# A change to a kernel

A Trainium2 kernel in raw Bass. Each change is traced through the code before it is run; then its result is given, and at the end why.

## The inputs

From the reference program:

~~~python
D_MODEL = 2048
BATCH = 1
SEQ = 512
DEPTH = 2
DEC_BATCH = 8
DEC_SEQ = 1
PAST_LEN = 2048
PAGE_SIZE = 128
GROUP_W = D_MODEL // 4
MIX_W = 4 * GROUP_W
A_HEADS = 4
A_HD = GROUP_W // A_HEADS
IDX_HEADS = 8
IDX_DIM = 64
TOPK_MAX = 256
Q_BLOCK = 128
R_HEADS = 4
R_DV = GROUP_W // R_HEADS
R_DK = R_DV // 2
R_QK = R_HEADS * R_DK
ROPE_BASE = 10000.0
M_HEADS = 4
M_DV = GROUP_W // M_HEADS
M_DK = M_DV // 2
M_QK = M_HEADS * M_DK
CONV_W = 4
G_HEADS = 4
G_DV = GROUP_W // G_HEADS
G_DK = G_DV // 2
G_QK = G_HEADS * G_DK
G_LOWRANK = 16
G_TAU = 16.0
CHUNK = 128
PLE_DIM = 256
EPS = 1e-6
N_IN = sum(w for _, w in IN_SPLITS)
kernel_name = 'hybrid_dsa_retention_mlstm_gla_step'
take_rows = jax.vmap(lambda a, i: a[i])
~~~

The reference program's inputs, by name, type and shape:

~~~text
x_prompt: float32 [1, 512, 2048]
x_sample: float32 [8, 1, 2048]
cache_k: float32 [2, 160, 128, 4, 128]
cache_v: float32 [2, 160, 128, 4, 128]
cache_kidx: float32 [2, 160, 128, 64]
page_table: int32 [8, 16]
state_ret: float32 [2, 8, 4, 64, 128]
state_mlstm_c: float32 [2, 8, 4, 128, 64]
state_mlstm_n: float32 [2, 8, 4, 64]
state_mlstm_m: float32 [2, 8, 4]
state_mlstm_conv: float32 [2, 8, 3, 512]
state_gla: float32 [2, 8, 4, 64, 128]
p_prompt: float32 [2, 1, 512, 256]
p_sample: float32 [2, 8, 1, 256]
norm_g: float32 [2, 2048]
w_in: float32 [2, 2048, 7776]
conv_w: float32 [2, 4, 512]
conv_b: float32 [2, 512]
m_igate_b: float32 [2, 4]
m_fgate_b: float32 [2, 4]
gla_wg2: float32 [2, 16, 256]
gla_bg2: float32 [2, 256]
ret_norm_g: float32 [2, 512]
mlstm_norm_g: float32 [2, 512]
gla_norm_g: float32 [2, 512]
w_out: float32 [2, 2048, 2048]
ple_w: float32 [2, 256, 2048]
ple_gate_w: float32 [2, 2048, 2048]
final_g: float32 [2048]
~~~

## The kernel

This version passes the check below. Parts that the changes do not touch are left out, as marked.

~~~python
import math
from contextlib import ExitStack
import concourse.bass as bass
import numpy as np
from concourse import mybir
from concourse.alu_op_type import AluOpType as ALU
F32 = mybir.dt.float32
F32R = mybir.dt.float32r
I32 = mybir.dt.int32
U32 = mybir.dt.uint32
ACT = mybir.ActivationFunctionType
AX = mybir.AxisListType
P = 128
D = 2048
KB = D // P
T = 512
B = 8
N = T + B
HALF = N // 2
TH, BH = T // 2, B // 2
DEPTH = 2
H = 4
GW = 512
DK, DV = 64, 128
C = 128
NCH = T // C
PLE = 256
PAGES, PAGE = 16, 128
PAST = PAGES * PAGE
POOL = 160
TOPK_P = 128
TOPK_S = 256
IH, ID = 8, 64
EPS = 1e-6
NEG = -1e30
# ... lines 36 to 40 left out
ROWS, _r = {}, 0
for _n in ("a_iq", "a_ik", "gates", "a_q", "a_k", "a_v", "a_z", "r_q", "r_k", "r_v", "r_z",
           "m_q", "m_k", "m_v", "m_z", "m_o", "g_q", "g_k", "g_v", "g_z"):
    ROWS[_n] = _r
    _r += {"a_ik": P, "gates": P}.get(_n, dict(SPLITS).get(_n, 0))
NU = _r
TI = NU // P
TO = D // P
GATE_ROW = {"g_lr": 0, "m_i": 32, "m_f": 64, "a_iw": 96}
assert TI % 2 == 0 and TO % 2 == 0
TILES = TI + 2 * TO + 2
KH = KB // 2
IN_ITEMS = 2 * TI
# ... lines 54 to 64 stand in the diff
for _c in range(T // C):
    PLAN += [(f"M{_c}.in", 1), (f"M{_c}.more", 0), (f"M{_c}.out", 1)]
PLAN += [("Ms.num", 2), ("Ms.normed", 0), ("in end", IN_ITEMS), ("G.logit", 2)]
for _c in range(T // C):
    PLAN += [(f"G{_c}.ready", 1), (f"G{_c}.in", 1), (f"G{_c}.out", 1)]
PLAN += [("Gs.state", 1), ("Gs.normed", 0), ("out end", TO)]
# ... lines 71 to 80 stand in the diff
        US[_n] = _r
        _w = 1 if _n in ("a_ik", "gates") else 4
# ... lines 83 to 107 left out
def tables():
    f = np.float32
    def table(where, width, **parts):
# ... lines 111 to 121 left out
    con = table(CON, NCON, ident=np.eye(P), ones=np.ones((P, P)), tri=q >= s, pen=np.where(q <= s, 0, NEG),
                gam=np.exp(g), expand=np.repeat(np.eye(B), H, 1), starts=np.tile(np.arange(PAGES) * PAGE, (P, 1)),
                delta=np.tile((np.arange(P)[:, None] // PAGES == np.arange(B)), (1, IH)) * (IH ** -0.5 * ID ** -0.5))
# ... lines 125 to 134 left out
    def step(self, name):
        if self.known:
            assert self.order[self.n % len(self.order)] == name, (name, self.order[self.n % len(self.order)])
        elif name not in self.order:
            self.order.append(name)
        self.n += 1
        return 1
    def at(self, layer, name):
        return layer * len(self.order) + (self.order.index(name) + 1 if self.known else 1)
def trunk(nc, ins, outs, order):
    known = bool(order)
    with ExitStack() as ctx:
        def sb(name, shape, dt=F32):
            return ctx.enter_context(nc.sbuf_tensor(name, shape, dt))
        def sem(name):
            return ctx.enter_context(nc.semaphore(name))
# ... lines 151 to 161 left out
        gat = sb("gat", [P, 2, HALF])
        ut = sb("ut", [P, TI, 2, BH])
        vn, att, on, tA, tB = (sb(x, [P, 512]) for x in ("vn", "att", "on", "tA", "tB"))
        kn, qi = sb("kn", [P, 256]), sb("qi", [P, 256])
        st = [sb(f"st{x}", [P, 4 * DV]) for x in "rmg"]
        nst = sb("nst", [P, H])
        gr = sb("gr", [P, 2, 2, HALF])
        ik = gr[:, 0]
        gcs = sb("gcs", [P, 24])
# ... lines 171 to 176 left out
        pg = sb("pg", [P, 8], I32)
        sm = sb("sm", [P, 48])
        eps = sb("eps", [P, 1])
        gp = [ctx.enter_context(nc.psum_tensor(f"gp{s}", [P, 2, 512], F32)) for s in range(2)]
        pA, pB, pC, pD = (ctx.enter_context(nc.psum_tensor(x, [P, 512], F32)) for x in ("pA", "pB", "pC", "pD"))
        def cn(name, rows=P):
            lo, hi = CON[name]
            return con[0:rows, lo:hi]
# ... lines 185 to 187 left out
        def flat(i, width=2048, rows=P):
            return slot[i][0:rows].rearrange("p a j t -> p (a j t)")[:, 0:width]
        ident = cn("ident")
        wide = lambda i: slot[i].rearrange("p a j t -> p a (j t)")
# ... lines 192 to 199 left out
        o32 = att[0:H * B, 3 * DK:3 * DK + DV]
# ... lines 201 to 212 stand in the diff
        q4, k4, v4 = (st[0][0:H * B, P * i:P * i + P] for i in range(3))
        logits = st[1][0:H * B, 0:TOPK_S + 1]
# ... lines 215 to 222 left out
        def bcast(ap, axis, shape):
            return ap.unsqueeze(axis).to_broadcast(shape)
# ... lines 225 to 228 left out
        emptied = [sem(f"tile_emptied{q}") for q in range(2)]
        stored = [sem(f"u_stored{s}") for s in range(2)]
        sig_done = [sem(f"gate_sigmoid{s}") for s in range(2)]
        s_in, s_par, s_y = sem("inputs_landed"), sem("params_landed"), sem("y_stored")
        s_ple = sem("ple_landed")
        eps_set, zeroed = sem("eps_set"), sem("zeroed")
        pe_done, act_done, dve_done = sem("pe_steps_done"), sem("act_steps_done"), sem("dve_steps_done")
        pe_at, act_at, dve_at = (Steps(order.setdefault(x, []), known) for x in ("pe", "act", "dve"))
        pe_done_last, act_done_last, dve_done_last = sem("pe_last_steps"), sem("act_last_steps"), sem("dve_last_steps")
        pe_last, act_last, dve_last = (Steps(order.setdefault(x, []), known) for x in ("pe_last", "act_last", "dve_last"))
# ... lines 239 to 246 stand in the diff
        ret_stored, ret_sample_stored, mix_stored = sem("ret_stored"), sem("ret_sample_stored"), sem("mix_stored")
        mlstm_conv_stored, mlstm_stored, mlstm_sample_stored = (sem(x) for x in (
            "mlstm_conv_stored", "mlstm_stored", "mlstm_sample_stored"))
        mlstm_kq_stored, mlstm_gates_stored = sem("mlstm_kq_stored"), sem("mlstm_gates_stored")
        gla_stored, gla_sample_stored, scores_stored = sem("gla_stored"), sem("gla_sample_stored"), sem("scores_stored")
        rows_stored = [sem(f"rows{i}_stored") for i in range(2)]
        NROWS = [(len(US_GROUPS) + 1) // 2, len(US_GROUPS) // 2]
# ... lines 254 to 269 left out
            def upto(self, point):
                end = min(PLAN_END[point] + self.shift, self.limit)
                if end > self.pos:
                    run(self.eng, self.pos, end, self.serve(self.L))
                    self.pos = end
# ... lines 275 to 279 left out
        u, usr, mix = outs["u"], ins["usr"], ins["mix"]
        u_tiles = lambda L, name, n: u[L * TI + ROWS[name] // P:L * TI + ROWS[name] // P + n].rearrange("a p n -> p a n")
        def u_stored(eng, L, tiles=TI):
            for q in range(2):
                eng.wait_ge(stored[q], 16 * (L * (TI // 2) + (tiles + 1 - q) // 2) + 16)
        @block.sync
# ... lines 286 to 291 stand in the diff
                if multiplied:
# ... lines 293 to 307 left out
            ahead = Window(sp, serve, 4, 2 * FREE_TILES + 4, IN_ITEMS + TO + 2)
# ... lines 309 to 319 left out
                sp.dma_start(slot[0][:].rearrange("p a j t -> p a (j t)"), u_tiles(L, "r_q", 4)).then_inc(ret_landed, 16)
# ... lines 321 to 324 left out
                sp.dma_start(slot[2][:].rearrange("p a j t -> p a (j t)"), u_tiles(L, "r_v", 4)).then_inc(ret_landed, 16)
# ... lines 326 to 344 left out
                    sp.dma_start(wide(0)[:, :, 3 + TH * half:3 + TH * half + TH], u_tiles(L, "m_q", 4)[:, :, HALF * half:HALF * half + TH]).then_inc(mlstm_landed, 16)
# ... lines 346 to 386 left out
            def gla(L):
                u_stored(sp, L)
                sp.wait_ge(dve_done, dve_at.at(L, "Ms.gated"))
                for i, name in ((0, "g_q"), (1, "g_v"), (2, "g_z")):
                    sp.dma_start(wide(i), u_tiles(L, name, 4)).then_inc(gla_landed, 16)
                ahead.upto("G3.out")
                sp.wait_ge(dve_done, dve_at.at(L, "G3.gated"))
                sp.dma_start(flat(4), ins["s_gla"][L]).then_inc(gla_state_landed, 16)
                rows_of_v(L, gla_state_landed, "g_v", 5)
                store_state(L, gla_stored, "gla_p", st[2])
                ahead.upto("Gs.state")
# ... lines 398 to 437 stand in the diff
                sp.wait_ge(mix_stored, 16 * (MIXES * L + 1))
# ... lines 439 to 441 left out
            def rows(L, *groups):
                for g in groups:
                    sp.wait_ge(act_done, act_at.at(L, f"rows{g}"))
                    lo, n = US_START[g], len(US_GROUPS[g]) * P
                    sp.dma_start(usr[L, :, lo:lo + n], (tA, tB)[g % 2][0:B, 0:n]).then_inc(rows_stored[g % 2], 16)
            for t in range(2):
                w_in_tile(0, t)
            for L in range(DEPTH):
                if L:
                    sp.wait_ge(dve_done, dve_at.at(L - 1, "h_gated"))
                sp.dma_start(par[:, :], ins["par"][L]).then_inc(s_par, 16)
                with sp.Fori(2, FREE_TILES + 2) as t:
# ... lines 454 to 460 stand in the diff
                rows(L, 6)
                mlstm(L)
                rows(L, 7)
                gla(L)
                sp.wait_ge(dve_done, dve_at.at(L, "Gs.gated"))
                sp.wait_ge(gla_sample_stored, 16 * (L + 1))
                sp.dma_start(slot[5][:, 0:2], ins["p"][L]).then_inc(s_ple, 16)
# ... lines 468 to 489 left out
        def _(pool):
# ... lines 491 to 500 left out
                return lambda p, o, within_in: cut_low(o % 2, p * 2 + (L * TILES + o // 2))
# ... lines 502 to 516 stand in the diff
                for n in range(16):
                    if n % 4 == 0:
                        pool.wait_ge(dve_done, dve_at.at(L, f"As.k{n // 4}"))
                    gather(values_gathered[n // 4], L, gathered(n), ins["cache_v"], rowi[:, n % 2 * B + n // 2:n % 2 * B + n // 2 + 1])
# ... lines 521 to 526 stand in the diff
                cuts.begin(L)
                dsa(L)
# ... lines 529 to 536 left out
        def _(act):
# ... lines 538 to 560 left out
            cuts = Window(act, serve, 2, 2 * FREE_TILES + 2, IN_ITEMS + TO + 2)
# ... lines 562 to 566 left out
            def rows(L, *groups):
                for g in groups:
                    n = len(US_GROUPS[g]) * P
                    act.wait_ge(pe_done, pe_at.at(L, f"rows{g}"))
                    if L or g >= 2:
                        act.wait_ge(rows_stored[g % 2], 16 * (L * NROWS[g % 2] + g // 2))
                    act.activation((tA, tB)[g % 2][0:B, 0:n], (pA, pB)[g % 2][0:B, 0:n], ACT.Copy).then_inc(act_done, act_at.step(f"rows{g}"))
# ... lines 574 to 621 left out
            def gla(L):
# ... lines 623 to 629 left out
                for c in range(NCH):
# ... lines 631 to 646 left out
                    act.activation(vn[:, :], pA[:, :], ACT.Copy).then_inc(act_done, act_at.step(f"G{c}.kv"))
# ... lines 648 to 650 left out
                for k in range(2):
                    last = act.activation(kn[:, B * k:B * k + B].rearrange("p (j b) -> p j b", j=2), slot[3][:, k, :, TH:HALF], ACT.Exp)
                last.then_inc(act_done, act_at.step("Gs.ea"))
# ... lines 654 to 659 stand in the diff
                for c in range(NCH):
                    act.wait_ge(pe_done, pe_at.at(L, f"A.v{c}"))
                    act.activation(vT(c), (pA, pB)[c % 2][:, :], ACT.Copy).then_inc(act_done, act_at.step(f"A.v{c}"))
                act.activation(slot[3], slot[3], ACT.Silu)
                act.wait_ge(rows_stored[0], 16 * (NROWS[0] * L + 3))
                act.wait_ge(rows_stored[1], 16 * (NROWS[1] * L + 2))
                for c in range(NCH):
# ... lines 667 to 688 left out
                    exp(3)
# ... lines 690 to 707 stand in the diff
            for L in range(DEPTH):
# ... lines 709 to 719 left out
                with act.Fori(0, FREE_TILES // 2) as p:
                    for q in range(2):
                        for s in range(2):
# ... lines 723 to 729 stand in the diff
                rows(L, 6)
# ... lines 731 to 734 left out
                for s in range(2):
                    act.wait_ge(consumed[s], L * TILES + TI + 1)
# ... lines 737 to 762 left out
                def gates(p, cuts=2):
# ... lines 764 to 783 left out
        @block.tensor
# ... lines 785 to 791 stand in the diff
                for k in range(KH):
# ... lines 793 to 813 left out
            tiles = Window(pe, serve, 0, 2 * FREE_TILES)
# ... lines 815 to 820 left out
            def turn_heads(L, tag, n=H, rows=P):
                pe.wait_ge(dve_done, dve_at.at(L, tag + ".normed"))
                for a in range(n):
                    last = pe.transpose(pC[:, a * P:a * P + rows], on[0:rows, a * DV:a * DV + DV], ident[0:rows, 0:rows])
# ... lines 825 to 831 stand in the diff
                    last.then_inc(pe_done, pe_at.step(f"rows{g}"))
            def head_rows(head):
                return slice((head % 2) * DK, (head % 2) * DK + DK)
            def retention(L):
                tiles.upto("R.load")
                pe.wait_ge(ret_landed, 16 * 8 * (L + 1))
                pe.wait_ge(dve_done, dve_at.at(L, "R.rope"))
# ... lines 839 to 937 left out
            def gla(L):
# ... lines 939 to 945 left out
                for c in range(NCH):
# ... lines 947 to 965 left out
                    recurrent_out(L, f"G{c}", st[2])
# ... lines 967 to 974 stand in the diff
                    pe.transpose(pC[:, c * P:c * P + P], gat[:, j, x], ident)
# ... lines 976 to 986 left out
                for c in range(NCH):
# ... lines 988 to 995 left out
                    for a in range(H + 1):
# ... lines 997 to 1006 left out
                        if a:
# ... lines 1008 to 1011 left out
                            last.then_inc(pe_done, pe_at.step(f"A{c}.pt{b}"))
                            pe.wait_ge(act_done, act_at.at(L, f"A{c}.pt{b}"))
                            for k in range(c + 1):
# ... lines 1015 to 1051 stand in the diff
                    last = pe.transpose(pA[0:H * B, x * P:x * P + P], lg[:, x * H * B:x * H * B + H * B], ident)
                last.then_inc(pe_done, pe_at.step("As.lt"))
# ... lines 1054 to 1069 left out
            for L in range(DEPTH):
                sumsq(pe_done, pe_at, act_done, act_at, L)
                pe.wait_ge(dve_done, dve_at.at(L, "in.low"))
                with pe.Fori(0, FREE_TILES // 2) as p:
# ... lines 1074 to 1080 stand in the diff
                retention(L)
                pe.wait_ge(dve_done, dve_at.at(L, "Rs.gated"))
                tiles.upto("M.tiles")
                rows(L, 6)
                mlstm(L)
                pe.wait_ge(dve_done, dve_at.at(L, "Ms.gated"))
                tiles.upto("in end")
# ... lines 1088 to 1112 left out
                pe.wait_ge(dve_done, dve_at.at(L, "gate.low"))
                with pe.Fori(0, TO // 2) as p:
                    for q in range(2):
                        pe.wait_ge(emptied[q], p + (L * EMPTIED + EMPTIED - TO // 2 + 1))
                        for s in range(2):
                            half_tile(q, s, p * 2 + (L * TILES + GATE_USE + q), KH * s, s == 0, s == 1)
# ... lines 1119 to 1125 stand in the diff
                    t = p * 4 + (o - IN_ITEMS)
                    dve.wait_ge(consumed[o % 2], use + 2)
                    hk = h[:, t:t + 1] if isinstance(t, int) else h[:, bass.ds(t, 1)]
                    dve.tensor_tensor(hk, hk, gp[o % 2][:, :, 0:HALF].unsqueeze(1), ALU.add).then_inc(emptied[o % 2], 1)
                return add
            adds = Window(dve, serve, -1, IN_ITEMS)
            def low(L, tag, blocks, step):
# ... lines 1133 to 1229 left out
            def mlstm(L):
# ... lines 1231 to 1246 left out
                t0 = ROWS["m_q"] // P
# ... lines 1248 to 1362 left out
            def gla(L):
# ... lines 1364 to 1422 left out
                for k in range(2):
                    dve.tensor_tensor(sv[:, :, k], sv[:, :, k], bcast(kn[:, B * k:B * k + B], 2, [P, B, DV]), ALU.mult)
# ... lines 1425 to 1433 stand in the diff
                dve.tensor_copy(iwt, pC[:, :].rearrange("p (c r) -> p c r", c=NCH)[:, :, GATE_ROW["a_iw"]:GATE_ROW["a_iw"] + IH]).then_inc(dve_done, dve_at.step("A.iw"))
                dve.wait_ge(act_done, act_at.at(L, "A.v3"))
                for c in range(NCH):
# ... lines 1437 to 1449 left out
                        dve.tensor_tensor(score[:, C * c:w], score[:, C * c:w], cn("pen"), ALU.add)
# ... lines 1451 to 1470 left out
                    pen = penal[:, 0:w] if c else cn("pen")
# ... lines 1472 to 1481 left out
                    def share(a):
# ... lines 1483 to 1486 left out
                        dve.tensor_scalar(p, p, sm[:, 12 + a:13 + a], None, ALU.mult).then_inc(dve_done, dve_at.step(f"A{c}.p{a}"))
                    for f, a in ((top, 0), (top, 1), (share, 0), (share, 1), (top, 2), (top, 3), (share, 2), (share, 3)):
                        f(a)
                    dve.wait_ge(pe_done, pe_at.at(L, f"A{c}.pv3"))
# ... lines 1491 to 1566 stand in the diff
                dve.tensor_reduce(sm[0:H * B, 0:1], st[0][0:H * B, 384:512], AX.X, ALU.add)
                dve.wait_ge(q_landed, 16 * 8 * (L + 1))
# ... lines 1569 to 1580 left out
                pen = tB[0:H * B, 0:TOPK_S + 1]
# ... lines 1582 to 1598 left out
                for j in range(2):
                    z = slot[3][:, :, j, TH:HALF]
# ... lines 1601 to 1606 stand in the diff
                dve.drain()
                for k in range(KB):
                    dve.scalar_tensor_tensor(sl[:, k], h[:, k], pr("norm", k, k + 1), ub[0][:, :, :], ALU.mult, ALU.mult).then_inc(dve_done, dve_at.step(f"scaled{k}"))
# ... lines 1610 to 1615 stand in the diff
                low(L, "out", out_blocks, "out.low")
# ... lines 1617 to 1655 left out
def lay_out(a):
    con, rtab, mtab = tables()
    off, at = {}, 0
# ... lines 1659 to 1671 left out
    def put(name, x, rows=P):
        par[:, :rows, PAR[name][0]:PAR[name][1]] = x.reshape(DEPTH, rows, -1)
    tiles = lambda x: x.reshape(DEPTH, -1, P).transpose(0, 2, 1)
# ... lines 1675 to 1685 left out
    rows = lambda p, s: np.concatenate([p.reshape(T, -1), s.reshape(B, -1)])
    conv = a["state_mlstm_conv"].reshape(DEPTH, B, 3, 4, P).transpose(0, 4, 3, 2, 1)
    pt = a["page_table"]
# ... lines 1689 to 1714 left out
SCRATCH = {"mix": (P, 8, N), "usr": (DEPTH, B, NUS), "kq": (DEPTH, B, 512), "gsc": (DEPTH, 3, H, B), "scores": (DEPTH, P, P)}
# ... lines 1716 to 1718 left out
    def rows(name, width):
        t = np.stack([token_major(u[i, ROWS[name]:ROWS[name] + width].reshape(-1, P if width >= P else width, 2, HALF)) for i in range(DEPTH)])
        return t[:, :T], t[:, T:]
# ... lines 1722 to 1739 left out
def program(arrays, order, nc):
    ins = {k: nc.dram_tensor(f"in_{k}", v.shape, mybir.dt.from_np(v.dtype), kind="ExternalInput").ap()
           for k, v in arrays.items()}
    ins |= {k: nc.dram_tensor(f"tmp_{k}", v, F32, kind="Internal").ap() for k, v in SCRATCH.items()}
    outs = {k: nc.dram_tensor(f"out_{k}", v, F32, kind="ExternalOutput").ap() for k, v in OUTS.items()}
# ... lines 1745 to 1755 left out
~~~

## The check

Each version is built for the chip and then run in the instruction-level simulator with its race detector on. The run must end, and the outputs must be finite and agree with the reference within bounds. A version can fail by a data race, a semaphore race, a deadlock, NaN or inf, wrong values, a read of memory that it has not written, or a refusal by the build. The simulator fills memory that was never written with NaN and refuses most reads of bytes that still belong to an earlier tile.

## Change 1, to the kernel above

~~~diff
--- before.py
+++ after.py
@@ -54,11 +54,12 @@
 PLE_USE = (IN_ITEMS + TO) // 2
 GATE_USE = PLE_USE + 2 + TO // 2
 EMPTIED = TI // 2 + TO // 2 + 1 + TO // 2 + TO // 2
-FREE_TILES = ROWS["r_q"] // P
-PLAN = [("in", 0), ("A.load", 2)]
+GROUP_TILES = {"A": ROWS["r_q"] // P, "R": ROWS["m_q"] // P, "M": ROWS["g_q"] // P}
+FREE_TILES = ROWS["a_q"] // P
+PLAN = [("in", 2), ("As.scores", 0), ("As.idx", 44), ("A.load", 2)]
 for _c in range(T // C):
     PLAN += ([(f"A{_c}.chosen", 1 + _c)] if _c else []) + [(f"A{_c}.b", 1)]
-PLAN += [("As.scores", 1), ("As.idx", 36), ("As.rows", 6), ("As.lt", 1), ("As.pt", 1), ("R.load", 4)]
+PLAN += [("As.rows", 6), ("As.lt", 1), ("As.pt", 1), ("R.load", 4)]
 for _c in range(T // C):
     PLAN += [(f"R{_c}.in", 1), (f"R{_c}.out", 1)]
 PLAN += [("Rs.state", 1), ("Rs.normed", 0), ("M.tiles", 0), ("M.kq", 4)]
@@ -71,10 +72,10 @@
 PLAN_END, _at = {}, 2 * FREE_TILES
 for _name, _n in PLAN:
     _at = min(_at + _n, IN_ITEMS + (TO if _name[0] == "G" else 0)) if _name != "out end" else IN_ITEMS + TO + 1
-    _at = max(_at, {"As.pt": 2 * ROWS["m_q"] // P, "M.tiles": 2 * ROWS["g_q"] // P}.get(_name, 0))
+    _at = max(_at, {"As.idx": 2 * GROUP_TILES["A"] + 1, "As.pt": 2 * GROUP_TILES["R"], "M.tiles": 2 * GROUP_TILES["M"]}.get(_name, 0))
     PLAN_END[_name] = _at
 US, US_GROUPS, US_START, _r = {}, [], [], 0
-for _names in (("a_q",), ("a_k",), ("a_v",), ("a_iq",), ("a_ik", "gates"), ("r_v",), ("m_o",), ("g_v",)):
+for _names in (("a_iq",), ("a_ik", "gates"), ("a_q",), ("a_k",), ("a_v",), ("r_v",), ("m_o",), ("g_v",)):
     US_START.append(_r)
     US_GROUPS.append([])
     for _n in _names:
@@ -201,12 +202,12 @@
         c32 = att[0:H * B, 3 * DK + DV:3 * DK + DV + 16]
         score, work, penal, tie = (flat(4)[:, T * i:T * i + T] for i in range(4))
         vT = lambda k: flat(5)[:, k * GW:k * GW + GW]
-        iwt = qi[:, 0:NCH * IH].rearrange("p (c i) -> p c i", c=NCH)
+        iwt = kn[:, 0:NCH * IH].rearrange("p (c i) -> p c i", c=NCH)
         iqs, iww, lg, wcol = (kn[:, 64 * i:64 * i + 64] for i in range(4))
         page_score = qi[:, P:2 * P]
         all_score = flat(2, 2080)[0:B, 0:PAST + 1]
         grf = gr[:, :, :, :].rearrange("p x j t -> p (x j t)")
-        idxf, idxu = grf[0:B, 0:TOPK_S], grf[0:B, TOPK_S:TOPK_S + 8].bitcast(U32)
+        idxf, idxu = grf[0:B, 0:TOPK_S], grf[0:B, TOPK_S:TOPK_S + 32].bitcast(U32)
         table, step = grf[:, 512:640].bitcast(I32), grf[:, 640:768]
         idxt, rowi = grf[:, 784:800], gcs[:, 8:24].bitcast(I32)
         iq8, ik8, iw8 = st[1][0:B, :], st[2][0:B, 0:ID], st[2][0:B, ID:ID + IH]
@@ -239,8 +240,8 @@
         ret_landed, ret_state_landed, ret_vrows_landed = sem("ret_landed"), sem("ret_state_landed"), sem("ret_vrows_landed")
         mlstm_landed, mlstm_rows_landed, mlstm_c_landed = sem("mlstm_landed"), sem("mlstm_rows_landed"), sem("mlstm_c_landed")
         gla_landed, gla_state_landed, mix_landed = sem("gla_landed"), sem("gla_state_landed"), sem("mix_landed")
-        dsa_landed, dsa_rows_landed, scores_landed, q_landed = (sem(x) for x in (
-            "dsa_landed", "dsa_rows_landed", "scores_landed", "q_landed"))
+        dsa_landed, dsa_rows_landed, index_rows_landed, scores_landed, q_landed = (sem(x) for x in (
+            "dsa_landed", "dsa_rows_landed", "index_rows_landed", "scores_landed", "q_landed"))
         kidx_gathered = [sem(f"kidx_gathered{i}") for i in range(2)]
         keys_gathered = [sem(f"keys_gathered{i}") for i in range(4)]
         values_gathered = [sem(f"values_gathered{i}") for i in range(4)]
@@ -286,6 +287,7 @@
         def _(sp):
             sp.dma_start(con[:, :], ins["con"]).then_inc(s_in, 16)
             sp.dma_start(h[:, :, :, :], ins["x"]).then_inc(s_in, 16)
+            sp.dma_start(pg[:, 0:1], ins["pages_col"]).then_inc(s_in, 16)
             def weights(s, use, src, multiplied=False):
                 sp.wait_ge(hi_cut[s], use + 1)
                 sp.wait_ge(lo_cut[s], use + 1)
@@ -398,40 +400,46 @@
                 sp.wait_ge(dve_done, dve_at.at(L, "Gs.state"))
                 sp.dma_start(outs["gla_s"][L], flat(4)).then_inc(gla_sample_stored, 16)
                 ahead.upto("out end")
-            def dsa(L):
-                if L:
-                    sp.wait_ge(gla_sample_stored, 16 * L)
-                u_stored(sp, L, FREE_TILES)
-                sp.dma_start(gat[:, :, :].rearrange("p j t -> p (j t)"), u[L * TI + ROWS["gates"] // P]).then_inc(dsa_landed, 16)
-                for i, name in ((0, "a_iq"), (1, "a_q"), (2, "a_k"), (3, "a_z"), (4, "a_v")):
-                    sp.dma_start(wide(i), u_tiles(L, name, 4)).then_inc(dsa_landed, 16)
-                sp.dma_start(gr[:, 0].rearrange("p j t -> p (j t)"), u[L * TI + ROWS["a_ik"] // P]).then_inc(dsa_landed, 16)
+            def index(L):
                 if L:
                     sp.wait_ge(ret_stored, 16 * 2 * L)
                     sp.wait_ge(mlstm_stored, 16 * 5 * L)
                     sp.wait_ge(gla_stored, 16 * 2 * L)
+                for q in range(2):
+                    sp.wait_ge(rows_stored[q], 16 * (NROWS[q] * L + 1))
+                sp.dma_start(iq8, usr[L, :, US["a_iq"]:US["a_iq"] + 512]).then_inc(index_rows_landed, 16)
+                sp.dma_start(ik8, usr[L, :, US["a_ik"]:US["a_ik"] + ID]).then_inc(index_rows_landed, 16)
+                x = US["gates"] + GATE_ROW["a_iw"]
+                sp.dma_start(iw8, usr[L, :, x:x + IH]).then_inc(index_rows_landed, 16)
+                for b in range(B):
+                    sp.dma_start(wcol[b * PAGES:b * PAGES + PAGES, 0:IH], usr[L, b, x:x + IH].partition_broadcast(PAGES)).then_inc(index_rows_landed, 16)
+                sp.dma_start(table, ins["pages"].rearrange("b p -> (b p)").partition_broadcast(P)).then_inc(index_rows_landed, 16)
+                ahead.upto("As.scores")
+                sp.wait_ge(dve_done, dve_at.at(L, "As.s15"))
+                sp.dma_start(ins["scores"][L], page_score).then_inc(scores_stored, 16)
+                sp.wait_ge(scores_stored, 16 * 1 * (L + 1))
+                sp.dma_start(all_score[:, 0:PAST], ins["scores"][L].rearrange("(b p) t -> b (p t)", b=B)).then_inc(scores_landed, 16)
+            def dsa(L):
+                if L:
+                    sp.wait_ge(gla_sample_stored, 16 * L)
+                ahead.upto("As.idx")
+                u_stored(sp, L, GROUP_TILES["A"])
+                sp.dma_start(gat[:, :, :].rearrange("p j t -> p (j t)"), u[L * TI + ROWS["gates"] // P]).then_inc(dsa_landed, 16)
+                for i, name in ((0, "a_iq"), (1, "a_q"), (3, "a_z"), (4, "a_v"), (2, "a_k")):
+                    if i == 2:
+                        sp.wait_ge(dve_done, dve_at.at(L, "As.rows"))
+                    sp.dma_start(wide(i), u_tiles(L, name, 4)).then_inc(dsa_landed, 16)
+                sp.dma_start(gr[:, 0].rearrange("p j t -> p (j t)"), u[L * TI + ROWS["a_ik"] // P]).then_inc(dsa_landed, 16)
+                rows(L, 2, 3, 4)
                 sp.wait_ge(rows_stored[0], 16 * (NROWS[0] * L + 3))
                 sp.wait_ge(rows_stored[1], 16 * (NROWS[1] * L + 2))
                 for a in range(H):
                     for dst, name in ((q4, "a_q"), (k4, "a_k"), (v4, "a_v")):
                         sp.dma_start(st[0][a:H * B:H, dst_col(name)], usr[L, :, US[name] + P * a:US[name] + P * a + P]).then_inc(dsa_rows_landed, 16)
-                sp.dma_start(iq8, usr[L, :, US["a_iq"]:US["a_iq"] + 512]).then_inc(dsa_rows_landed, 16)
-                sp.dma_start(ik8, usr[L, :, US["a_ik"]:US["a_ik"] + ID]).then_inc(dsa_rows_landed, 16)
-                x = US["gates"] + GATE_ROW["a_iw"]
-                sp.dma_start(iw8, usr[L, :, x:x + IH]).then_inc(dsa_rows_landed, 16)
-                for b in range(B):
-                    sp.dma_start(wcol[b * PAGES:b * PAGES + PAGES, 0:IH], usr[L, b, x:x + IH].partition_broadcast(PAGES)).then_inc(dsa_rows_landed, 16)
-                sp.dma_start(pg[:, 0:1], ins["pages_col"]).then_inc(dsa_rows_landed, 16)
                 ahead.upto("A3.b")
                 sp.wait_ge(dve_done, dve_at.at(L, "A3.gated"))
-                sp.dma_start(table, ins["pages"].rearrange("b p -> (b p)").partition_broadcast(P)).then_inc(scores_landed, 16)
-                ahead.upto("As.scores")
-                sp.wait_ge(dve_done, dve_at.at(L, "As.s15"))
-                sp.dma_start(ins["scores"][L], page_score).then_inc(scores_stored, 16)
                 for b in range(B):
                     sp.dma_start(q_all(b), usr[L, b, US["a_q"]:US["a_q"] + GW].partition_broadcast(P)).then_inc(q_landed, 16)
-                sp.wait_ge(scores_stored, 16 * 1 * (L + 1))
-                sp.dma_start(all_score[:, 0:PAST], ins["scores"][L].rearrange("(b p) t -> b (p t)", b=B)).then_inc(scores_landed, 16)
                 ahead.upto("As.pt")
                 sp.wait_ge(dve_done, dve_at.at(L, "As.gated"))
                 sp.dma_start(mix[:, 4:8], wide(3)).then_inc(mix_stored, 16)
@@ -454,7 +462,8 @@
                     w_in_tile(L, t)
                 ahead.begin(L)
                 ahead.upto("in")
-                rows(L, 0, 1, 2, 3, 4)
+                rows(L, 0, 1)
+                index(L)
                 dsa(L)
                 rows(L, 5)
                 retention(L)
@@ -502,15 +511,15 @@
             cuts = Window(pool, serve, 2, 2 * FREE_TILES + 2, IN_ITEMS + TO + 2)
             def gather(group, L, dst, src, rows):
                 pool.indirect_dma_start(dst, None, src, bass.IndirectOffsetOnAxis(ap=rows, axis=0)).then_inc(group, 16)
+            def gather_kidx(L, x):
+                gather(kidx_gathered[x % 2], L, flat(x % 2), ins["cache_kidx"], pg[:, 1 + x:2 + x])
             def dsa(L):
+                cuts.upto("in")
+                for x in (2, 3):
+                    pool.wait_ge(pe_done, pe_at.at(L, f"As.t{4 * x - 5}"))
+                    gather_kidx(L, x)
                 cuts.upto("A3.b")
                 pool.wait_ge(dve_done, dve_at.at(L, "A3.gated"))
-                for x in range(4):
-                    if x >= 2:
-                        pool.wait_ge(pe_done, pe_at.at(L, f"As.t{4 * x - 5}"))
-                    gather(kidx_gathered[x % 2], L, flat(x % 2), ins["cache_kidx"], pg[:, 1 + x:2 + x])
-                cuts.upto("As.idx")
-                pool.wait_ge(dve_done, dve_at.at(L, "As.rows"))
                 for n in range(16):
                     gather(keys_gathered[n // 4], L, gathered(n), ins["cache_k"], rowi[:, n % 2 * B + n // 2:n % 2 * B + n // 2 + 1])
                 cuts.upto("As.rows")
@@ -521,6 +530,9 @@
             for s in range(2):
                 cut_low(s, 0)
             for L in range(DEPTH):
+                pool.wait_ge(dve_done, dve_at.at(L, "in.low"))
+                for x in range(2):
+                    gather_kidx(L, x)
                 with pool.Fori(1, FREE_TILES + 1) as t:
                     for s in range(2):
                         cut_low(s, t + L * TILES)
@@ -654,6 +666,13 @@
                 cuts.upto("Gs.state")
                 root(L, "Gs", "Gs", H * B, 1)
                 cuts.upto("out end")
+            def index(L):
+                for g in range(16):
+                    act.wait_ge(pe_done, pe_at.at(L, f"As.t{g}"))
+                    if g >= 2:
+                        act.wait_ge(pe_done, pe_at.at(L, f"As.m{g - 2}"))
+                    act.activation((vn, on)[g % 2][:, :], (pA, pB)[g % 2][:, :], ACT.Copy).then_inc(act_done, act_at.step(f"As.kt{g}"))
+                cuts.upto("As.idx")
             def dsa(L):
                 cuts.upto("A.load")
                 act.wait_ge(dsa_landed, 16 * 7 * (L + 1))
@@ -690,18 +709,13 @@
                     turned(2)
                     cuts.upto(f"A{c}.b")
                     turned(3)
-                for g in range(16):
-                    act.wait_ge(pe_done, pe_at.at(L, f"As.t{g}"))
-                    if g >= 2:
-                        act.wait_ge(pe_done, pe_at.at(L, f"As.m{g - 2}"))
-                    act.activation((vn, on)[g % 2][:, :], (pA, pB)[g % 2][:, :], ACT.Copy).then_inc(act_done, act_at.step(f"As.kt{g}"))
                 cuts.upto("As.rows")
                 act.wait_ge(dve_done, dve_at.at(L, "As.max"))
                 act.activation(logits, logits, ACT.Exp, bias=sm[0:H * B, 1:2], accum_out=sm[0:H * B, 2:3]).then_inc(act_done, act_at.step("As.e"))
                 act.wait_ge(pe_done, pe_at.at(L, "As.pt"))
                 act.activation(kn[:, 0:64], pA[:, 0:64], ACT.Copy).then_inc(act_done, act_at.step("As.pt"))
                 cuts.upto("As.pt")
-            act.wait_ge(s_in, 32)
+            act.wait_ge(s_in, 48)
             act.wait_ge(eps_set, 1)
             for s in range(2):
                 cut_high(s, 0)
@@ -723,7 +737,10 @@
                             cut_high(s, p * 2 + (L * TILES + q + 1))
                         store_u(L, q, p, p * 2 + q)
                 cuts.begin(L)
-                rows(L, 0, 1, 2, 3, 4)
+                cuts.upto("in")
+                rows(L, 0, 1)
+                index(L)
+                rows(L, 2, 3, 4)
                 dsa(L)
                 rows(L, 5)
                 retention(L)
@@ -785,7 +802,7 @@
         def _(pe):
             for s in range(2):
                 pe.sem_inc(consumed[s], 1)
-            pe.wait_ge(s_in, 32)
+            pe.wait_ge(s_in, 48)
             def half_tile(q, s, use, k0, start, stop):
                 pe.wait_ge(hi_cut[s], use + 2)
                 pe.wait_ge(lo_cut[s], use + 2)
@@ -825,7 +842,7 @@
                 last.then_inc(pe_done, pe_at.step(tag + ".turned"))
             def rows(L, *groups):
                 for g in groups:
-                    if g in (2, 3, 4):
+                    if g in (3, 4):
                         pe.wait_ge(act_done, act_at.at(L, f"rows{g - 2}"))
                     for i, t in enumerate(US_GROUPS[g]):
                         last = pe.transpose((pA, pB)[g % 2][0:B, i * P:i * P + P], ut[:, t].rearrange("p j b -> p (j b)"), ident)
@@ -967,8 +984,40 @@
                     tiles.upto(f"G{c}.out")
                     turn_heads(L, f"G{c}")
                 sample_out(L, "Gs", 4)
+            def index(L):
+                pe.wait_ge(dve_done, dve_at.at(L, "As.iqs"))
+                def scores(g):
+                    pe.wait_ge(act_done, act_at.at(L, f"As.kt{g}"))
+                    if g:
+                        pe.wait_ge(dve_done, dve_at.at(L, f"As.s{g - 1}"))
+                    for i in range(4):
+                        for e, bank in enumerate((pC, pD)):
+                            r = slice(e * ID, e * ID + ID)
+                            last = pe.matmul(bank[:, g % 2 * 256 + i * 64:g % 2 * 256 + i * 64 + 64], (vn, on)[g % 2][r, i * P:i * P + P],
+                                             iqs[r, :], start=True, stop=True)
+                    last.then_inc(pe_done, pe_at.step(f"As.m{g}"))
+                for g in range(16):
+                    if g % 4 == 0:
+                        pe.wait_ge(kidx_gathered[g // 4 % 2], 16 * (2 * L + g // 8 + 1))
+                    if g >= 2:
+                        pe.wait_ge(act_done, act_at.at(L, f"As.kt{g - 2}"))
+                    for i in range(4):
+                        x = g % 4 * 512 + i * P
+                        last = pe.transpose((pA, pB)[g % 2][:, i * P:i * P + P], flat(g // 4 % 2)[:, x:x + P], ident)
+                    last.then_inc(pe_done, pe_at.step(f"As.t{g}"))
+                    if g:
+                        scores(g - 1)
+                scores(15)
+                tiles.upto("As.scores")
+                tiles.upto("As.idx")
+                pe.wait_ge(dve_done, dve_at.at(L, "As.idx"))
+                for x in range(2):
+                    last = pe.transpose(pA[:, x * B:x * B + B], idxf[:, x * P:x * P + P], ident[0:B, 0:B])
+                last.then_inc(pe_done, pe_at.step("As.tr"))
+                pe.wait_ge(dve_done, dve_at.at(L, "As.rows"))
             def dsa(L):
                 tiles.upto("A.load")
+                pe.wait_ge(act_done, act_at.at(L, "rows4"))
                 pe.wait_ge(dsa_landed, 16 * 7 * (L + 1))
                 for c in range(NCH):
                     j, x = cols(c)
@@ -1015,37 +1064,9 @@
                                 last = pe.matmul(pC[:, b * C:b * C + C], vT(k)[:, b * DV:b * DV + DV], (vn, on)[b % 2][:, k * C:k * C + C],
                                                  start=(k == 0), stop=(k == c))
                             last.then_inc(pe_done, pe_at.step(f"A{c}.pv{b}"))
-                pe.wait_ge(dve_done, dve_at.at(L, "As.iqs"))
                 pe.wait_ge(dve_done, dve_at.at(L, "A3.gated"))
-                def scores(g):
-                    pe.wait_ge(act_done, act_at.at(L, f"As.kt{g}"))
-                    if g:
-                        pe.wait_ge(dve_done, dve_at.at(L, f"As.s{g - 1}"))
-                    for i in range(4):
-                        for e, bank in enumerate((pC, pD)):
-                            r = slice(e * ID, e * ID + ID)
-                            last = pe.matmul(bank[:, g % 2 * 256 + i * 64:g % 2 * 256 + i * 64 + 64], (vn, on)[g % 2][r, i * P:i * P + P],
-                                             iqs[r, :], start=True, stop=True)
-                    last.then_inc(pe_done, pe_at.step(f"As.m{g}"))
-                for g in range(16):
-                    if g % 4 == 0:
-                        pe.wait_ge(kidx_gathered[g // 4 % 2], 16 * (2 * L + g // 8 + 1))
-                    if g >= 2:
-                        pe.wait_ge(act_done, act_at.at(L, f"As.kt{g - 2}"))
-                    for i in range(4):
-                        x = g % 4 * 512 + i * P
-                        last = pe.transpose((pA, pB)[g % 2][:, i * P:i * P + P], flat(g // 4 % 2)[:, x:x + P], ident)
-                    last.then_inc(pe_done, pe_at.step(f"As.t{g}"))
-                    if g:
-                        scores(g - 1)
-                scores(15)
-                tiles.upto("As.scores")
-                tiles.upto("As.idx")
-                pe.wait_ge(dve_done, dve_at.at(L, "As.idx"))
-                for x in range(2):
-                    pe.transpose(pA[:, x * B:x * B + B], idxf[:, x * P:x * P + P], ident[0:B, 0:B])
                 pe.matmul(pB[0:H * B, 0:TOPK_S], cn("expand", B), qi[0:B, 0:TOPK_S], start=True, stop=True)
-                pe.matmul(pB[0:H * B, TOPK_S:TOPK_S + 1], cn("expand", B), sm[0:B, 40:41], start=True, stop=True).then_inc(pe_done, pe_at.step("As.tr"))
+                pe.matmul(pB[0:H * B, TOPK_S:TOPK_S + 1], cn("expand", B), sm[0:B, 40:41], start=True, stop=True).then_inc(pe_done, pe_at.step("As.pen"))
                 tiles.upto("As.rows")
                 pe.wait_ge(dve_done, dve_at.at(L, "As.k3"))
                 for x in range(2):
@@ -1074,7 +1095,12 @@
                     for q in range(2):
                         in_tile(L, q, p)
                 tiles.begin(L)
-                rows(L, 0, 1, 2, 3, 4)
+                tiles.upto("in")
+                for q in range(2):
+                    pe.wait_ge(emptied[q], L * EMPTIED + FREE_TILES // 2 + 1)
+                rows(L, 0, 1)
+                index(L)
+                rows(L, 2, 3, 4)
                 dsa(L)
                 pe.wait_ge(dve_done, dve_at.at(L, "As.gated"))
                 rows(L, 5)
@@ -1119,7 +1145,7 @@
             sumsq(pe_done_last, pe_last, act_done_last, act_last, 0)
         @block.vector
         def _(dve):
-            dve.wait_ge(s_in, 32)
+            dve.wait_ge(s_in, 48)
             def serve(L):
                 def add(p, o, within_in):
                     use = p * 2 + (L * TILES + o // 2)
@@ -1425,9 +1451,77 @@
                 dve.drain()
                 dve.tensor_tensor(sv, sv, vb, ALU.add).then_inc(dve_done, dve_at.step("Gs.state"))
                 sample_norm(L, "Gs", slot[2], False)
+            LOW = -3e38
+            def index(L):
+                dve.wait_ge(index_rows_landed, 16 * 12 * (L + 1))
+                for q in range(2):
+                    dve.wait_ge(rows_stored[q], 16 * (NROWS[q] * L + 1))
+                t0 = ROWS["a_iq"] // P
+                for r in range(2):
+                    for e in range(2):
+                        dve.tensor_copy(iqs[r * ID:r * ID + ID].rearrange("p (a e b) -> p a e b", e=2, b=B)[:, :, e],
+                                        ut[e * ID:e * ID + ID, t0:t0 + 4].rearrange("p a j b -> p a (j b)"))
+                dve.tensor_tensor(iww.rearrange("p (i b) -> p i b", b=B), cn("delta").rearrange("p (i b) -> p i b", b=B),
+                                  bcast(wcol[:, 0:IH], 2, [P, IH, B]), ALU.mult)
+                dve.drain().then_inc(dve_done, dve_at.step("As.iqs"))
+                dve.tensor_tensor(iq8.rearrange("p (i d) -> p i d", i=IH), iq8.rearrange("p (i d) -> p i d", i=IH),
+                                  bcast(ik8, 1, [B, IH, ID]), ALU.mult)
+                dve.drain()
+                dots = st[2][0:B, 72:80]
+                dve.tensor_reduce(dots, iq8.rearrange("p (i d) -> p i d", i=IH), AX.X, ALU.add)
+                dve.drain()
+                dve.scalar_tensor_tensor(dots, dots, 0.0, iw8, ALU.max, ALU.mult)
+                dve.drain()
+                dve.tensor_reduce(st[2][0:B, 80:81], dots, AX.X, ALU.add)
+                dve.drain()
+                dve.tensor_scalar(all_score[:, PAST:PAST + 1], st[2][0:B, 80:81], (IH * ID) ** -0.5, None, ALU.mult)
+                for g in range(16):
+                    dve.wait_ge(pe_done, pe_at.at(L, f"As.m{g}"))
+                    t = (tA, tB)[g % 2]
+                    for e, bank in enumerate((pC, pD)):
+                        dve.scalar_tensor_tensor(t[:, 256 * e:256 * e + 256].rearrange("p (i n) -> p i n", i=4),
+                                                 bank[:, g % 2 * 256:g % 2 * 256 + 256].rearrange("p (i n) -> p i n", i=4), 0.0,
+                                                 bcast(iww, 1, [P, 4, 64]), ALU.max, ALU.mult)
+                    dve.drain()
+                    dve.tensor_reduce(page_score[:, 8 * g:8 * g + 8].rearrange("p (i e) -> p e i", e=2),
+                                                t[:, :].rearrange("p (e i n) -> p e i n", e=2, i=4), AX.X, ALU.add).then_inc(dve_done, dve_at.step(f"As.s{g}"))
+                dve.wait_ge(scores_landed, 16 * (L + 1))
+                m8 = gcs[0:B, 0:8]
+                with dve.Fori(0, TOPK_S // 32) as i:
+                    for j in range(4):
+                        dve.max(m8, all_score)
+                        dve.drain()
+                        dve.max_index(idxu[:, j * 8:j * 8 + 8], m8, all_score)
+                        dve.match_replace(all_score, m8, all_score, LOW)
+                        dve.drain()
+                    dve.tensor_copy(idxf[:, bass.ds(i * 32, 32)], idxu)
+                dve.drain()
+                pidx = qi[0:B, 0:TOPK_S]
+                dve.tensor_scalar(pidx, idxf, float(PAST), NEG, ALU.is_equal, ALU.mult)
+                dve.drain()
+                dve.tensor_reduce(sm[0:B, 41:42], pidx, AX.X, ALU.min)
+                dve.tensor_scalar(idxf, idxf, float(PAST - 1), None, ALU.min)
+                dve.drain()
+                dve.tensor_scalar(sm[0:B, 40:41], sm[0:B, 41:42], 0.0, NEG, ALU.is_equal, ALU.mult).then_inc(dve_done, dve_at.step("As.idx"))
+                dve.tensor_scalar(tB[:, 0:P], table, float(PAGE), None, ALU.mult)
+                dve.drain()
+                old, new = tB[:, 0:P].rearrange("p (b i) -> p b i", b=B), step.rearrange("p (b i) -> p b i", b=B)
+                dve.tensor_copy(new[:, :, 0:1], old[:, :, 0:1])
+                dve.scalar_tensor_tensor(new[:, :, 1:PAGES], old[:, :, 1:PAGES], -float(PAGE), old[:, :, 0:PAGES - 1], ALU.add, ALU.subtract)
+                dve.wait_ge(pe_done, pe_at.at(L, "As.tr"))
+                dve.tensor_copy(idxt, pA[:, 0:2 * B])
+                dve.drain()
+                passed = tB[:, 256:512].rearrange("p (n i) -> p n i", i=PAGES)
+                dve.tensor_tensor(passed, bcast(idxt, 2, [P, 2 * B, PAGES]), bcast(cn("starts"), 1, [P, 2 * B, PAGES]), ALU.is_ge)
+                dve.drain()
+                dve.tensor_tensor(tB[:, 256:512].rearrange("p (x n) -> p x n", x=2), tB[:, 256:512].rearrange("p (x n) -> p x n", x=2),
+                                  bcast(step, 1, [P, 2, P]), ALU.mult)
+                dve.drain()
+                dve.tensor_reduce(sm[:, 0:2 * B], passed, AX.X, ALU.add)
+                dve.drain()
+                dve.scalar_tensor_tensor(rowi, sm[:, 0:2 * B], float(L * POOL * PAGE), idxt, ALU.add, ALU.add).then_inc(dve_done, dve_at.step("As.rows"))
             def dsa(L):
-                LOW = -3e38
-                m8, count, left = gcs[:, 0:8], gcs[:, 8:9], gcs[:, 9:10]
+                m8, count, left = gcs[:, 0:8], sm[:, 42:43], sm[:, 43:44]
                 dve.wait_ge(pe_done, pe_at.at(L, "A.v3"))
                 dve.wait_ge(rows_stored[0], 16 * (NROWS[0] * L + 3))
                 dve.wait_ge(rows_stored[1], 16 * (NROWS[1] * L + 2))
@@ -1491,76 +1585,8 @@
                     j, x = cols(c)
                     z = slot[3][:, :, j, x]
                     dve.tensor_tensor(z, pC[:, :].rearrange("p (a t) -> p a t", a=4), z, ALU.mult).then_inc(dve_done, dve_at.step(f"A{c}.gated"))
-                    if c == 0:
-                        dve.wait_ge(dsa_rows_landed, 16 * 24 * (L + 1))
-                        page = sm[:, 40:41]
-                        dve.tensor_copy(page, pg[:, 0:1])
-                        t0 = ROWS["a_iq"] // P
-                        for r in range(2):
-                            for e in range(2):
-                                dve.tensor_copy(iqs[r * ID:r * ID + ID].rearrange("p (a e b) -> p a e b", e=2, b=B)[:, :, e],
-                                                ut[e * ID:e * ID + ID, t0:t0 + 4].rearrange("p a j b -> p a (j b)"))
-                        dve.tensor_tensor(iww.rearrange("p (i b) -> p i b", b=B), cn("delta").rearrange("p (i b) -> p i b", b=B),
-                                          bcast(wcol[:, 0:IH], 2, [P, IH, B]), ALU.mult)
-                        dve.drain()
-                        for x in range(4):
-                            dve.tensor_scalar(pg[:, 1 + x:2 + x], page, 4.0, float(4 * POOL * L + x), ALU.mult, ALU.add)
-                        dve.drain().then_inc(dve_done, dve_at.step("As.iqs"))
-                dve.tensor_tensor(iq8.rearrange("p (i d) -> p i d", i=IH), iq8.rearrange("p (i d) -> p i d", i=IH),
-                                  bcast(ik8, 1, [B, IH, ID]), ALU.mult)
-                dve.drain()
-                dots = st[2][0:B, 72:80]
-                dve.tensor_reduce(dots, iq8.rearrange("p (i d) -> p i d", i=IH), AX.X, ALU.add)
-                dve.drain()
-                dve.scalar_tensor_tensor(dots, dots, 0.0, iw8, ALU.max, ALU.mult)
-                dve.drain()
-                dve.tensor_reduce(st[2][0:B, 80:81], dots, AX.X, ALU.add)
-                dve.drain()
-                dve.tensor_scalar(all_score[:, PAST:PAST + 1], st[2][0:B, 80:81], (IH * ID) ** -0.5, None, ALU.mult)
-                for g in range(16):
-                    dve.wait_ge(pe_done, pe_at.at(L, f"As.m{g}"))
-                    t = (tA, tB)[g % 2]
-                    for e, bank in enumerate((pC, pD)):
-                        dve.scalar_tensor_tensor(t[:, 256 * e:256 * e + 256].rearrange("p (i n) -> p i n", i=4),
-                                                 bank[:, g % 2 * 256:g % 2 * 256 + 256].rearrange("p (i n) -> p i n", i=4), 0.0,
-                                                 bcast(iww, 1, [P, 4, 64]), ALU.max, ALU.mult)
-                    dve.drain()
-                    dve.tensor_reduce(page_score[:, 8 * g:8 * g + 8].rearrange("p (i e) -> p e i", e=2),
-                                                t[:, :].rearrange("p (e i n) -> p e i n", e=2, i=4), AX.X, ALU.add).then_inc(dve_done, dve_at.step(f"As.s{g}"))
-                dve.wait_ge(scores_landed, 16 * 2 * (L + 1))
-                m8 = gcs[0:B, 0:8]
-                with dve.Fori(0, TOPK_S // 8) as i:
-                    dve.max(m8, all_score)
-                    dve.drain()
-                    dve.max_index(idxu, m8, all_score)
-                    dve.match_replace(all_score, m8, all_score, LOW)
-                    dve.drain()
-                    dve.tensor_copy(idxf[:, bass.ds(i * 8, 8)], idxu)
-                dve.drain()
-                pidx = qi[0:B, 0:TOPK_S]
-                dve.tensor_scalar(pidx, idxf, float(PAST), NEG, ALU.is_equal, ALU.mult)
-                dve.drain()
-                dve.tensor_reduce(sm[0:B, 41:42], pidx, AX.X, ALU.min)
-                dve.tensor_scalar(idxf, idxf, float(PAST - 1), None, ALU.min)
-                dve.drain()
-                dve.tensor_scalar(sm[0:B, 40:41], sm[0:B, 41:42], 0.0, NEG, ALU.is_equal, ALU.mult).then_inc(dve_done, dve_at.step("As.idx"))
-                dve.tensor_scalar(tB[:, 0:P], table, float(PAGE), None, ALU.mult)
-                dve.drain()
-                old, new = tB[:, 0:P].rearrange("p (b i) -> p b i", b=B), step.rearrange("p (b i) -> p b i", b=B)
-                dve.tensor_copy(new[:, :, 0:1], old[:, :, 0:1])
-                dve.scalar_tensor_tensor(new[:, :, 1:PAGES], old[:, :, 1:PAGES], -float(PAGE), old[:, :, 0:PAGES - 1], ALU.add, ALU.subtract)
-                dve.wait_ge(pe_done, pe_at.at(L, "As.tr"))
-                dve.tensor_copy(idxt, pA[:, 0:2 * B])
-                dve.drain()
-                passed = tB[:, 256:512].rearrange("p (n i) -> p n i", i=PAGES)
-                dve.tensor_tensor(passed, bcast(idxt, 2, [P, 2 * B, PAGES]), bcast(cn("starts"), 1, [P, 2 * B, PAGES]), ALU.is_ge)
-                dve.drain()
-                dve.tensor_tensor(tB[:, 256:512].rearrange("p (x n) -> p x n", x=2), tB[:, 256:512].rearrange("p (x n) -> p x n", x=2),
-                                  bcast(step, 1, [P, 2, P]), ALU.mult)
-                dve.drain()
-                dve.tensor_reduce(sm[:, 0:2 * B], passed, AX.X, ALU.add)
-                dve.drain()
-                dve.scalar_tensor_tensor(rowi, sm[:, 0:2 * B], float(L * POOL * PAGE), idxt, ALU.add, ALU.add).then_inc(dve_done, dve_at.step("As.rows"))
+                dve.wait_ge(dsa_rows_landed, 16 * 12 * (L + 1))
+                dve.wait_ge(pe_done, pe_at.at(L, "As.pen"))
                 dve.tensor_copy(tB[0:H * B, 0:TOPK_S + 1], pB[0:H * B, 0:TOPK_S + 1])
                 dve.tensor_tensor(st[0][0:H * B, 384:512], q4, k4, ALU.mult)
                 dve.drain()
@@ -1601,6 +1627,11 @@
                     last = dve.tensor_tensor(z, iww[:, H * B + 16 * j:H * B + 16 * j + 16].rearrange("p (b a) -> p a b", b=BH), z, ALU.mult)
                 last.then_inc(dve_done, dve_at.step("As.gated"))
             for L in range(DEPTH):
+                page = sm[:, 40:41]
+                dve.tensor_copy(page, pg[:, 0:1])
+                dve.drain()
+                for x in range(4):
+                    dve.tensor_scalar(pg[:, 1 + x:2 + x], page, 4.0, float(4 * POOL * L + x), ALU.mult, ALU.add)
                 dve.wait_ge(act_done, act_at.at(L, "rms"))
                 dve.reciprocal(ub[0][:, :, :], ub[0][:, :, :])
                 dve.wait_ge(s_par, 16 * (L + 1))
@@ -1610,6 +1641,7 @@
                 dve.drain()
                 low(L, "in", [(k, sl[:, k]) for k in range(KB)], "in.low")
                 adds.begin(L)
+                index(L)
                 dsa(L)
                 retention(L)
                 mlstm(L)
~~~

### Trace

**1. Hunks in order.**
- Constants: `FREE_TILES` becomes 6 (a_iq 4, a_ik 1, gates 1); `GROUP_TILES` gives A 22, R 34, M 50; PLAN and US_GROUPS are reordered.
- Views: `iwt` moves to kn; `idxu` grows to 32 columns.
- Semaphores: `index_rows_landed` is added; `s_in` rises to 48.
- SP: a new `index`, and a shorter `dsa`.
- Pool: kidx gathers are split around the first loop.
- ACT: `index` before rows 2-4.
- PE: `index` moved; As.pen split from As.tr.
- DVE: `index` moved; `count`/`left` go to sm 42, 43; page indices are made at layer start.

**2. Plan numbers.** The start is 12. "in" gives 14, As.scores 14, As.idx 58 (above the floor of 45), A.load 60, A0.b 61, A1.b 64, A2.b 68, A3.b 73, As.rows 79, As.pt 81 (floor 68), R.load 85. IN_ITEMS is 124, so nothing clamps here. FREE_TILES//2 = 3 pairs, so the first window item, 12, is tile 6 with q=0, and parity holds.

**3. Could the first window lock?** PE runs items 12 and 13. ACT and Pool cut through item 15; cutting 14 and 15 needs PE's 12 and 13, which PE runs before any new wait. SP loads through 17, which needs cuts 14 and 15, and both cutters do those in `upto("in")`. PE then waits `emptied[q] >= L*EMPTIED + 4`. The gate loop's same "+ 1" shows a base of one, so 4 means three tiles of each parity, tiles 0 to 5. ACT's loop covers those. No cycle.

**4. rows 0 and 1.** They transpose ut tiles 0-5 into pA and pB. SP stores each group, once to `rows_stored[0]` and once to `rows_stored[1]`. NROWS is 4 and 4; SP and DVE wait 16*(4L+1) on both. Group 2 cannot add early, since its PE part follows As.rows. The later waits +3 (groups 0, 2, 4) and +2 (1, 3) match.

**5. Index loads.** They count 3 + 8 + 1 = 12, matching `16 * 12 * (L + 1)`. dsa keeps 4 * 3 = 12. scores_landed has one per layer and its wait is `16 * (L + 1)`. s_in has three DMAs, and the printed waits say 48. For L=1 the loads into st[1] and st[2] still wait for ret, mlstm and gla stores.

**6. kidx gathers.** Do they read pg before it is written? DVE writes pg 1-4 at layer start; drains precede "in.low", for which Pool waits. Page 0 is covered by s_in 48, and the copy to sm 40 is drained before its use. Slots 0 and 1: x=2 waits As.t3 and x=3 waits As.t7, the last transposes of x=0 and x=1. PE expects 16*(2L+1) at g=0, 4 and 16*(2L+2) at g=8, 12. Each group semaphore gets two gathers a layer, the second issued only after the first was consumed. What else uses slots 0 and 1 before in.low is left out.

**7. PSUM and tA/tB in index.** As.t0 overwrites pA after PE's wait for As.iqs; DVE reached that after rows_stored, so ACT had evacuated both banks. DVE writes tA/tB after the same wait. Could ACT's rows2 write tA under DVE? It needs PE's rows2, which follows PE's As.rows wait; DVE's last read of tB (`tensor_reduce(sm[:, 0:2 * B], passed`) precedes As.rows, with a drain. PE group 2 lost nothing needed: pA's last reader, the idxt copy, is before As.rows. Group 3 finds pB emptied by kt15. Group 4 waits act rows2, and dsa waits act rows4 before pA is reused.

**8. The 44 items to As.idx.** SP reaches `ahead.upto("As.idx")` after As.s15 and the score round trip, loading through 61. ACT cuts through 59, Pool through 74 as loads allow. PE runs through 57, which does not need Pool's later items. Pool may stall at item 62 until SP's A3.b, but nothing waits on its gathers before then. ACT stores through tile 27, so `u_stored(sp, L, 22)` is met, and ut tiles 6-17 are ready for rows 2-4.

**9. SP dsa loads.** Slot 0 and 1 loads follow As.s15, hence all sixteen transposes. Slot 2 holds all_score: a_k waits As.rows. a_ik overwrites grf 0:520, which covers idxf, idxu and table columns 512:520; it sits after the same wait, and PE's As.tr read is inside that wait. SP then runs rows 2, 3, 4; act rows4 needs group 2 stored, which SP issues first.

**10. Top-k loop.** 256//32 = 8 trips, four rounds of 8 each. idxu columns j*8 fill 0:32 within grf 256:288, clear of table at 512. match_replace is drained before the next max; the copy follows the j=3 drain. On the next trip max and drain precede the first max_index, so the copy has finished reading. Last trip writes 224:256. The drains matter: the Trainium skill's VectorE page says issue order alone leaves same-engine read-after-write unsafe.

**11. Values kept across prefill.** rowi is gcs 8:24; `m8` takes 0:8 and count/left left gcs. pidx is qi[0:8, 0:256]; iwt left qi for kn 0:32, whose iqs was last read by As.m15. sm 40 must survive to As.pen; count and left are at 42 and 43, the shares at 12+a. Other qi or sm uses in prefill are left out. page_score overlaps pidx, but scores_landed comes after the stored wait.

**12. After A3.gated.** PE writes pB for As.pen; DVE waits As.pen before copying it. Removed Pool wait As.rows: A3.gated is a later DVE step, so rowi is ready. q_all now waits A3.gated in place of As.s15; As.s15 is earlier on DVE. PE's prefill reads ended with pv3. q_all's own location is not printed.

**13. Layer 1.** The rewrite of pg and sm 40 follows DVE's As.pen wait and the consumed gathers. Pool's in.low wait delays its cuts, yet PE's input matmuls wait for in.low too, so no circle appears.

**14. Weighing.** No printed line yields a fault. The riskiest new access is a_k and a_ik loading over all_score and idxf, closed by `sp.wait_ge(dve_done, dve_at.at(L, "As.rows"))`. Unseen aliases of qi, sm and q_all leave some doubt. The forecast is a pass.

Verdict before the run: it passes the check (chance of passing: 75 in 100).

### Result

The version deadlocked.

~~~text
DeadlockException: Deadlock detected!
simulate(): machine quiescent with 5 timeline(s) still parked — deadlock:
  Core 0: SP waits for ACT, ACT waits for SP.
  The program has branches, so an instruction said to be still to come may never run.
  Core 0: SP is stuck at I-370 (DMACopy, kernel.py:454): act_steps_done (Sem121) is 127 and must be >= 128. ACT I-2827 (Activation, kernel.py:585) would add 1, but comes 17 instructions after I-2802, where ACT is stuck; 312 more instructions would add to it.
  Core 0: ACT is stuck at I-2802 (EventSemaphore, just before kernel.py:557): w_landed0 (Sem100) is 784 and must be >= 800. SP I-385 (DMACopy, kernel.py:296) would add 16, but comes 12 instructions after I-370, where SP is stuck; 53 more instructions would add to it.
  Core 0: PE is stuck at I-8217 (EventSemaphore, just before kernel.py:812): tile_emptied1 (Sem109) is 24 and must be >= 25. ACT I-2807 (Activation, kernel.py:563) would add 1, but comes 4 instructions after I-2802, where ACT is stuck; 46 more instructions would add to it.
  Core 0: PL is stuck at I-1654 (RegisterAlu, just before kernel.py:507): w_landed0 (Sem100) is 784 and must be >= 800. SP I-385 (DMACopy, kernel.py:296) would add 16, but comes 12 instructions after I-370, where SP is stuck; 53 more instructions would add to it.
  Core 0: DVE is stuck at I-18283 (EventSemaphore, just before kernel.py:1261): rows0_stored (Sem161) is 48 and must be >= 64. SP I-370 (DMACopy, kernel.py:454) would add 16, but SP is stuck at it; 4 more instructions would add to it.
~~~

## Trying a fix

SP waits for ACT's 128th step at its rows DMA. DVE's line, `rows0_stored` 48 against 64, marks it as group 6. ACT needs `w_landed0` 800, the landing of item 98. The new start of 12 makes `Rs.state` 94, while the floor `"M.tiles": 2 * GROUP_TILES["M"]` now binds at 100; before, it never did. SP has therefore loaded only through item 97 when it enters `rows(L, 6)`, but ACT and PE serve `M.tiles` before group 6. SP must serve `M.tiles` first too. The same lowered plan leaves PE ending at tile 49 before it transposes `m_o`: its waits cover stores only through tile 47, and `in end` gains a second jump, 118 to 124. A floor of `IN_ITEMS - 12`, 112, closes both: PE runs tiles 50 to 55, and the M points again reach 124.

~~~diff
--- before.py
+++ after.py
@@ -73,5 +73,5 @@
 for _name, _n in PLAN:
     _at = min(_at + _n, IN_ITEMS + (TO if _name[0] == "G" else 0)) if _name != "out end" else IN_ITEMS + TO + 1
-    _at = max(_at, {"As.idx": 2 * GROUP_TILES["A"] + 1, "As.pt": 2 * GROUP_TILES["R"], "M.tiles": 2 * GROUP_TILES["M"]}.get(_name, 0))
+    _at = max(_at, {"As.idx": 2 * GROUP_TILES["A"] + 1, "As.pt": 2 * GROUP_TILES["R"], "M.tiles": max(2 * GROUP_TILES["M"] + 4, IN_ITEMS - 12)}.get(_name, 0))
     PLAN_END[_name] = _at
 US, US_GROUPS, US_START, _r = {}, [], [], 0
@@ -468,4 +468,5 @@
                 rows(L, 5)
                 retention(L)
+                ahead.upto("M.tiles")
                 rows(L, 6)
                 mlstm(L)
~~~

SP now loads through item 115 before it waits for group 6. ACT cuts through 113 and PE consumes through 111, so each load finds its slot freed. PE's tiles 50 and 51 wait until tiles 48 and 49 are emptied, before the `m_o` transposes. The M points add 12 items and end at 124, so `in end` adds none. The risk is a left-out call order in `mlstm`, or a race that the deadlock hid. Chance of passing: 72 in 100.

The patched version passed the check.

The run confirms that the cycle is gone; it tested neither hunk alone, and the patched version was not run on a chip. SP's `ahead.upto("M.tiles")` cures the printed cycle, but a floor above 100 is needed too: at 100 ACT would store tile 49 only after the mLSTM loads, which SP holds back until tile 49 is stored. The floor of 112 adds more order than needed: PE runs 12 more items before `rows(L, 6)` that could have overlapped the mLSTM. "118 to 124" is false: 100 + 4 + 8 + 2 is 114. ACT's call order and PE's tile waits were read into left-out lines.

## Why change 1 failed

Each engine's stream is in order, so a queue that parks on a consumer's step must already have issued every load which that consumer needs first. SP's and PE's printed streams show the order, and the deadlock message supplies what the left-out lines hide: ACT waits for item 98 before it reaches its group 6 step. In the passing kernel `Rs.state` ended at 117, above the floor of 100, so `M.tiles` added no item and SP needed no call for it.

A second rule concerns the data: PE may transpose the `m_o` tiles of `ut` only after they are emptied. At 117 PE had gone 17 items past 100, so its later tiles likely held it back long enough. At 100 that margin is gone, likely a race behind the deadlock (no run showed it).

A chip would hang too, on an unsatisfiable set of waits in the words of the Trainium skill's page on debugging hangs.

The trace in hindsight. Step 2 went wrong: it listed the plan only to "R.load 85" and added "nothing clamps here", which covers the `IN_ITEMS` cap and not the floors beyond. Carrying both plans on to `M.tiles`, and reading SP's printed sequence from `retention(L)` straight to `rows(L, 6)` beside PE's printed `tiles.upto("M.tiles")`, would have pointed to the gap before the run, though the ends of SP's and ACT's `retention` are left out.

Step 8 did the right supply count, but only for `As.idx`; step 14's "No printed line yields a fault" rested on stopping there. No step asked what orders PE's `rows(L, 6)` reads of `ut` after emptying, though step 3 noted such a wait for groups 0 and 1. The patched version supplies that order through extra items; the same pair of waits on `emptied`, at the M group's tile count, would be the direct form, with a floor above 100 so that ACT stores tile 49 before its group 6 step. The counts in steps 3, 5 and 6 agree with the code.

To carry over. When a change moves the start of a prefetch plan, recompute every plan point to the end, floors included, and wherever a point now adds items that it did not add before, by a floor or otherwise, check that the loading queue reaches them before its next wait on a consumer of those items.
